# A change to a kernel

A Trainium2 kernel in raw Bass. Each change is traced through the code before it is run; then its result is given, and at the end why.

## The inputs

From the reference program:

~~~python
D_MODEL = 2048
BATCH = 1
SEQ = 512
DEPTH = 1
SB_HEADS = 8
SB_HEAD_DIM = 128
SB_WIDTH = SB_HEADS * SB_HEAD_DIM
SB_BLOCK = 128
HG_HEADS = 8
HG_KEY_DIM = 128
HG_VAL_DIM = 128
HG_K_WIDTH = HG_HEADS * HG_KEY_DIM
HG_V_WIDTH = HG_HEADS * HG_VAL_DIM
HG_CHUNK = 64
IN_COLS = 3 * SB_WIDTH + 2 * HG_K_WIDTH + 2 * HG_V_WIDTH + 2 * D_MODEL
D_FF = 5632
CONV_WIDTH = 3
EPS = 1e-6
kernel_name = "hybrid_stickbreaking_hgrn2_convffn"
_drawn_inputs = setup_inputs
def setup_inputs(seed: int = 0) -> dict:
    key = jax.random.key(seed)
    ks = jax.random.split(key, 16)
    f32 = jnp.float32
    nrm = lambda k, shape, s: jax.random.normal(k, shape, f32) * s
    return {
        "x": nrm(ks[0], (BATCH, SEQ, D_MODEL), 1.0),
        "g_mix": 1.0 + nrm(ks[1], (DEPTH, D_MODEL), 0.02),
        "w_in": nrm(ks[2], (DEPTH, D_MODEL, IN_COLS), D_MODEL ** -0.5),
        "g_q": 1.0 + nrm(ks[3], (DEPTH, SB_HEAD_DIM), 0.02),
        "g_k": 1.0 + nrm(ks[4], (DEPTH, SB_HEAD_DIM), 0.02),
        "lb_logits": nrm(ks[5], (DEPTH + 1, HG_K_WIDTH), 0.5),
        "g_hg_out": 1.0 + nrm(ks[6], (DEPTH, HG_VAL_DIM), 0.02),
        "p_a": nrm(ks[7], (DEPTH, SB_WIDTH, D_MODEL), SB_WIDTH ** -0.5),
        "p_b": nrm(ks[8], (DEPTH, HG_V_WIDTH, D_MODEL), HG_V_WIDTH ** -0.5),
        "w_o": nrm(ks[9], (DEPTH, D_MODEL, D_MODEL), D_MODEL ** -0.5),
        "g_ffn": 1.0 + nrm(ks[10], (DEPTH, D_MODEL), 0.02),
        "w_up": nrm(ks[11], (DEPTH, D_MODEL, 2 * D_FF), D_MODEL ** -0.5),
        "conv_w": nrm(ks[12], (DEPTH, CONV_WIDTH, 2 * D_FF), CONV_WIDTH ** -0.5),
        "conv_b": nrm(ks[13], (DEPTH, 2 * D_FF), 0.02),
        "w_down": nrm(ks[14], (DEPTH, D_FF, D_MODEL), D_FF ** -0.5),
    }
def setup_inputs(seed=0):
    import zlib
    import numpy as np
    out = dict(_drawn_inputs(seed))
    spreads = {}
    factors = {'g_mix': 4.102,
     'g_q': 28.393,
     'g_k': 26.674,
     'lb_logits': 2.908,
     'g_hg_out': 8.0,
     'g_ffn': 13.263,
     'conv_b': 13.085}
    for name, (base, spread) in spreads.items():
        noise = np.random.default_rng([zlib.crc32(name.encode()), seed]).standard_normal(out[name].shape)
        drawn = base * np.exp(spread * noise) if base else spread * noise
        out[name] = __import__('jax').numpy.asarray(drawn.astype(out[name].dtype))
    for name, factor in factors.items():
        out[name] = (out[name] * factor).astype(out[name].dtype)
    return out
~~~

## The kernel

This version passes the check below. Parts that the changes do not touch are left out, as marked.

~~~python
import numpy as np
import concourse.bass as bass
from concourse import mybir
F32 = mybir.dt.float32
F32R = mybir.dt.float32r
I32 = mybir.dt.int32
ALU = mybir.AluOpType
ACT = mybir.ActivationFunctionType
P = 128
SEQ = 512
DM = 2048
KT = DM // P
# ... lines 13 to 17 left out
MASKED = -(2.0 ** 100)
UK = 8
UC = UK * P
WSLOTS = 4
LEAD = 2
NB = SEQ // P
SUB = [2, 8, 32]
VC4 = 192
STAGE4 = SEQ + NB * VC4
HEAD_UNITS = 14
HEAD_TILES = 7
HEADS_PER_BODY = 2
BODY1 = HEADS_PER_BODY * HEAD_UNITS
UNITS1 = HEADS * HEAD_UNITS
UNITS2 = 2 * KT
UNITS3 = 2 * KT
GROUP = 4
GATES = 2 * KT
GATE_TILES = 8
GATE_PAIRS = (GATES - GATE_TILES) // 2
PAIR_SLOTS = GATE_PAIRS * (KT // 2)
START_G = UNITS1
START_P = START_G + 2 * GATE_TILES
START2 = START_P + PAIR_SLOTS
RAWS, PLACES = 3, 3
FOURTH = 11
START3 = START2 + UNITS2
START4 = START3 + UNITS3
HALF = SEQ // 2
KP = KT // 2
CYCLE = KP + GROUP
RING = 6
SC = 4 * P
WC = 7 * P
GROUPS_F = [[0, 1]] + [list(range(4 * g + 2, 4 * g + 6)) for g in range(10)] + [[FT - 2, FT - 1]]
STAGES, END_STAGES, END = 2, 8, 168
LAST = 2
XS = [(0, 1), (1, 2), (2, 3), (3, 4)] + [(k, k + 2) for k in range(4, KT, 2)]
WARM, HALVED = 14, 3
ROUNDED = 2
def feed_forward_slots():
    def whole(c, g):
        nonlocal d
        d += 1
        return (c, d - 1, GROUPS_F[g], True, True)
    slots, d = [], 0
    for f in range(FT):
        slots += [("up", f, kp) for kp in range(KP)]
        if 2 <= f < 6:
            slots += [("down", [whole(c, 0), whole(c + 1, 0)]) for c in range(4 * (f - 2), 4 * (f - 1), 2)]
        elif f >= 6:
            slots += [("down", [whole(c, (f - 2) // 4)]) for c in range((f - 2) % 4 * 4, (f - 2) % 4 * 4 + 4)]
    def pair(c):
        nonlocal d
        d += 2
        return [("down", [(c, d - 2, GROUPS_F[10], True, False)]),
                ("down", [(c, d - 2, GROUPS_F[11], False, True), (c + 1, d - 1, GROUPS_F[11], True, False)]),
                ("down", [(c + 1, d - 1, GROUPS_F[10], False, True)])]
    slots += pair(8)
    slots += [("down", [whole(c, 11), whole(c + 1, 11)]) for c in range(0, 8, 2)]
    return slots + pair(10) + pair(12) + pair(14)
TABLE = feed_forward_slots()
SLOTS = len(TABLE)
NPRE, NGATE, BATCH = 24, PAIR_SLOTS // 2, 12
LANES = 3
UPS = [sum(t[0] == "up" for t in TABLE[NPRE:n]) for n in range(SLOTS + 1)]
START_F = [TABLE.index(("up", f, 0)) for f in range(FT)]
assert [t[1] for t in TABLE[:NPRE]] == [f for f in range(3) for _ in range(KP)] and NPRE % RING == 0
assert SLOTS == 528
DOWNS = sorted((d, c) for t in TABLE if t[0] == "down" for c, d, _, _, last in t[1] if last)
assert END == min(part[1] for t in TABLE[START_F[-1] + CYCLE:] for part in t[1])
assert [d for d, c in DOWNS] == list(range((len(GROUPS_F) - 1) * KT + 8))
S4, A12, A22, A11, S1, S3, S2 = range(7)
B21, B22, B11, T1, T3, T2, T4 = range(7)
PRODUCTS = [(A11, B11, 0, 0), (S2, T2, 0, 1), (A12, B21, 1, 0), (S4, B22, 1, 1),
            (A22, T4, 2, 0), (S1, T1, 2, 1), (S3, T3, 3, 0)]
DVE_STEPS4 = 7
WIDE = 7
WIDE_PRODUCTS = [(A11, B11), (S2, T2), (S3, T3), (A22, T4), (S1, T1), (A12, B21), (S4, B22)]
EARLY = 3
# ... lines 98 to 103 stand in the diff
ROW = [0, 512, 896, 1152, 1280]
P_MIX, P_FFN, P_CONV = 0, KT, 2 * KT
P_LB0 = P_CONV + 2 * FT * 4
P_LB1 = P_LB0 + HEADS
P_GQ = P_LB1 + HEADS
P_GK, P_GH = P_GQ + 1, P_GQ + 2
NPAR = P_GQ + 3
EXP_LN_SET, SIGMOID_SET = 6, 2
SUMSQ = [{2: "q", 4: "k", 21: "out"}, {6: "q", 7: "k", 21: "out"}]
T_UNITS = [5, 6, 8, 10, 11, 12, 14]
def raw_place(j):
    return j % RAWS if j < FOURTH else (3, 2, 0, 1)[(j - FOURTH) % 4]
def raw_loads(j):
    return sum(raw_place(i) == raw_place(j) for i in range(j + 1))
class Steps:
    def __init__(self, eng, sem):
        self.eng, self.sem, self.base, self.n = eng, sem, 0, 0
    def did(self, ins):
        ins.then_inc(self.sem, 1)
        self.n += 1
    def wait(self, back=0):
        self.eng.wait_ge(self.sem, self.base + (self.n - back))
def build_program(nc, x_t, wstream, wgates, wslots, wfirst, params, out_t):
    gates_dram = nc.dram_tensor("gates_scratch", (KT, 2, P, SEQ), F32, kind="Internal").ap()
    sums_dram = nc.dram_tensor("sums_scratch", (NGATE + NPRE, P, WC), F32, kind="Internal").ap()
    base = (nc.sbuf_base + 63) // 64 * 64
    T = SEQ * 4
    def sb(name, cols, at, dt=F32):
        return nc.alloc_sbuf_tensor_at(name, [P, cols], dt, offset=base + at)
    w_raw = [sb(f"w_raw{j}", UC, 8 * UC * j) for j in range(WSLOTS)]
    w_lo = [sb(f"w_lo{j}", UC, 8 * UC * j, F32R) for j in range(WSLOTS)]
    w_hi = [sb(f"w_hi{j}", UC, 8 * UC * j + 4 * UC, F32R) for j in range(WSLOTS)]
    g_raw = [sb(f"g_raw{j}", WC, 4 * WC * j) for j in range(RAWS)]
    g_hi = [sb(f"g_hi{j}", WC, 4 * WC * (RAWS + 2 * j), F32R) for j in range(PLACES)]
    g_lo = [sb(f"g_lo{j}", WC, 4 * WC * (RAWS + 2 * j + 1), F32R) for j in range(PLACES)]
    assert 4 * WC * (RAWS + 2 * PLACES) <= 8 * WSLOTS * UC
    R1 = 12 * WSLOTS * UC
    R2 = R1 + 2 * KT * T
    R3 = R2 + KT * T
    R4 = R3 + KT * T
    u_both = sb("u_both", 2 * KT * SEQ, R1, F32R)
    u_hi, u_lo = u_both[:, 0:KT * SEQ], u_both[:, KT * SEQ:2 * KT * SEQ]
    m_hi = sb("m_hi", KT * SEQ, R1, F32R)
    m_raw = sb("m_raw", KT * SEQ, R1 + KT * T)
    m_lo = sb("m_lo", KT * SEQ, R1 + KT * T, F32R)
    x_in = sb("x_in", KT * SEQ, R2)
    y_raw = sb("y_raw", KT * SEQ, R2)
    y_lo = sb("y_lo", KT * SEQ, R2, F32R)
    x_sq = sb("x_sq", KT * SEQ, R3)
    y_hi = sb("y_hi", KT * SEQ, R3, F32R)
    NZ = ROW[4]
    za = sb("za", NZ, R3)
    SP = NZ + 3 * P
    OWN = [4 * P, 0, 10 * P, 9 * P]
    sp = sb("sp", SP, R3 + 4 * NZ)
    sp_lo = sb("sp_lo", SP, R3 + 4 * NZ, F32R)
    sp_hi = sb("sp_hi", SP, R3 + 4 * NZ + 4 * SP, F32R)
    assert 13 * P == SP and 4 * NZ + 8 * SP <= 12 * NZ + 4 * (SEQ + 2 * P)
    xl = sb("xl", len(SUB) * STAGE4, R3)
    assert len(SUB) * STAGE4 <= 3 * NZ
    at = R3 + 12 * NZ
    NP = SEQ + SEQ // 2
    prod, prod_lo = sb("prod", NP, 32 * 1024), sb("prod_lo", NP, 32 * 1024, F32R)
    prod_hi = sb("prod_hi", NP, 32 * 1024 + 4 * NP, F32R)
    qn_hi, qn_lo = sb("qn_hi", SEQ, 32 * 1024, F32R), sb("qn_lo", SEQ, 32 * 1024 + T, F32R)
    kn_hi, kn_lo = (sb(n, 2 * P, 32 * 1024 + 2 * T + j * 8 * P, F32R) for j, n in enumerate(("kn_hi", "kn_lo")))
    assert 2 * T + 16 * P <= 8 * NP
    S = sb("S", NB * SEQ, at)
    cq = sb("cq", 6 * P, at + NB * T)
    kc = sb("kc", SEQ, at + NB * T + 4 * 6 * P)
    pre = sb("pre", SEQ, at + NB * T + 4 * 6 * P + T)
    suf = sb("suf", SEQ, at + NB * T + 4 * 6 * P + 2 * T)
    assert at + NB * T + 4 * 6 * P + 3 * T <= R4
    tile = [R4 + j * T for j in range(12)]
    qn, kn, v_in, v_tok = (sb(n, SEQ, tile[j]) for j, n in enumerate(("qn", "kn", "v_in", "v_tok")))
    sq, ms, rs, tmp, r_tok, og = (sb(n, SEQ, tile[4 + j]) for j, n in
                                  enumerate(("sq", "ms", "rs", "tmp", "r_tok", "og")))
    TOP = ROW[2]
    S_hi, S_lo = sb("S_hi", TOP, 40 * 1024, F32R), sb("S_lo", TOP, 40 * 1024 + 4 * TOP, F32R)
    v_hi2, v_lo2 = sb("v_hi2", 2 * P, 40 * 1024 + 8 * TOP, F32R), sb("v_lo2", 2 * P, tile[3], F32R)
# ... lines 184 to 260 left out
    tile_out = sem("tile_out")
# ... lines 262 to 284 left out
    gw_step, gw_sums, gate_step = sem("gw_step"), sem("gw_sums"), sem("gate_step")
# ... lines 286 to 310 left out
    def cols(t, j, n=SEQ):
        return t[:, bass.ds(j * n, n)] if not isinstance(j, int) else t[:, j * n:(j + 1) * n]
    def col(t, j):
        return t[:, bass.ds(j, 1)] if not isinstance(j, int) else t[:, j:j + 1]
# ... lines 315 to 341 left out
    def own_blocks(t):
        a = t[:, 4 * P:4 * P + 1]
        first = bass.AP(tensor=a.tensor, offset=a.offset, ap=[list(a.ap[0]), [3 * P, 2], [1, 2 * P]])
        return (first, 2 * P), (blocks_at(t, 0, 3 * P, NB), P), (blocks_at(t, 10 * P, 2 * P, 2), P)
# ... lines 346 to 393 left out
    with nc.Block() as block:
        @block.sync
        def _(sp_):
            def load_unit(n, slot):
                sp_.dma_start(w_raw[slot][:, :], wstream[n, :, :]
                              if isinstance(n, int) else wstream[bass.ds(n, 1), :, :]
                              .rearrange("o p c -> (o p) c")).then_inc(w_in_slot[slot], 16)
            def load_slot(n, ring):
                sp_.dma_start(w4_raw[ring][:, 0:SC], wslots[n, :, :]
                              if isinstance(n, int) else wslots[bass.ds(n, 1), :, :]
# ... lines 404 to 430 left out
            for j in range(PAIR_SLOTS):
# ... lines 432 to 443 left out
            for slot in range(WSLOTS):
                if slot == 0:
                    sp_.wait_ge(w_ready, START2 - 1)
                else:
                    sp_.wait_ge(w_ready, START2)
                    sp_.wait_ge(unit_done, START2 + slot + 1)
                load_unit(START_P + slot, slot)
            with sp_.Fori(START2 // WSLOTS + 1, START4 // WSLOTS) as r:
                for slot in range(WSLOTS):
                    sp_.wait_ge(unit_done, r * WSLOTS + (slot + 1))
                    load_unit(r * WSLOTS + (slot - PAIR_SLOTS), slot)
# ... lines 455 to 482 left out
        def _(pool):
# ... lines 484 to 535 left out
            def load_gates(c, j):
                src = gates_dram[c, :, :, :] if isinstance(c, int) else \
# ... lines 538 to 584 left out
        def _(act):
# ... lines 586 to 590 left out
            def split_ahead(start, i, body, p):
                q = p + LEAD
                before = PAIR_SLOTS if start >= START_P else 0
                if isinstance(i, int):
                    n = start + i * body + q
                    if WSLOTS + 1 < n < START4:
                        split_hi(n, n % WSLOTS, 16 * ((n - before) // WSLOTS + 1))
                else:
                    assert start % WSLOTS == 0 and body % WSLOTS == 0
                    split_hi(i * body + (start + q), q % WSLOTS,
                             i * (16 * body // WSLOTS) + 16 * ((start + q - before) // WSLOTS + 1))
# ... lines 602 to 725 left out
                if p == 16 + late:
                    act.wait_ge(lev_done, per(2, 2))
                    act.activation(S[:, P:SEQ], Z[2][:, 0:3 * P], ACT.Copy)
                    act.activation(S[:, SEQ + 2 * P:2 * SEQ], Z[3][:, 0:2 * P], ACT.Copy)
                    act.activation(S[:, 2 * SEQ + 3 * P:3 * SEQ], Z[3][:, 2 * P:3 * P],
                                   ACT.Copy).then_inc(cross_ready, 1)
                if p == 18 + late:
                    act.wait_ge(sel_ready, per(2, 2))
                    for b in range(2):
                        ins = act.activation(S_hi[:, ROW[b]:ROW[b + 1]], S[:, b * SEQ + b * P:(b + 1) * SEQ],
                                             ACT.Copy)
                    ins.then_inc(S_hi_ready, 1)
                if p == 19 + late:
                    act.wait_ge(mix_done, per(2, 2))
                    act.activation(cols(y_raw, per(1, HEADS)), misc_b[:, :], ACT.Copy)
                if p == 20:
                    squares_of(misc_b[:, :])
                if p == 21:
                    inv_sqrt_start(ms_ready, nth("out"), rs_ready)
            def phase1_body(i):
                for hh in range(HEADS_PER_BODY):
                    for p in range(HEAD_UNITS):
                        early = i == 0 and hh == 1
                        if not (early and p in (3, 5)):
                            split_ahead(0, i, BODY1, hh * HEAD_UNITS + p)
                        if early and p in (2, 4):
                            split_ahead(0, i, BODY1, hh * HEAD_UNITS + p + 1)
                        if not i == hh == 0:
                            head_steps(i, hh - 1, HEAD_UNITS + p)
                        head_steps(i, hh, p)
            for i in range(HEADS // HEADS_PER_BODY):
                phase1_body(i)
            def gate_hi(j):
                if j % 2 == 0:
                    act.wait_ge(g_raw_in[raw_place(j)], 16 * raw_loads(j))
                else:
                    act.wait_ge(gw_sums, j // 2 + 1)
                act.wait_ge(unit_done, WSLOTS + START_P + ((-1, 0, 0)[j] if j < PLACES else j - PLACES + 1))
                act.activation(g_hi[j % PLACES][:, :], g_raw[raw_place(j)][:, :], ACT.Copy).then_inc(w_hi_ready, 1)
            def gate_copy(k):
                act.wait_ge(gate_step, GATE_STEPS * k)
                for c, b in enumerate(gate_banks(k)):
                    if c < 6:
                        act.wait_ge(early_done, 6 * k + c + 1)
                    else:
                        act.wait_ge(unit_done, gate_unit(k))
                    act.activation(g_parts.rearrange("p (a x) -> p a x", a=2)[:, :, 2 * c * SEQ + HALF:2 * c * SEQ + SEQ],
                                   bank[b].rearrange("p (a c) -> p a c", a=2), ACT.Copy).then_inc(p1_ready, 1)
            def high_sums(kp):
                act.wait_ge(t_ready, kp + 1)
                act.activation(t_hi[kp][:, :], t_raw[:, :], ACT.Copy).then_inc(t_hi_ready, 1)
            YC = GROUP * SEQ
            def y_high(c):
                if c == 0:
                    steps.wait()
                if c == 2:
                    act.wait_ge(yb_ready, HEADS)
                act.wait_ge(unit_done, gate_unit(GATE_PAIRS - 2) + c + 1)
                act.activation(y_hi[:, c * YC:(c + 1) * YC], y_raw[:, c * YC:(c + 1) * YC],
                               ACT.Copy).then_inc(y_hi_ready, 1)
            for u in range(2 * GATE_TILES):
                if u + LEAD < 2 * GATE_TILES:
                    split_ahead(START_G, 0, 0, u)
                if u == 2 * GATE_TILES - 1:
                    gate_hi(0)
                if u == 0:
                    load_tables(EXP_LN_SET)
                head_steps(HEADS // HEADS_PER_BODY, -1, HEAD_UNITS + u)
                if u in T_UNITS:
                    high_sums(T_UNITS.index(u))
            for j in range(PAIR_SLOTS):
                if j == 0:
                    gate_hi(1)
                if j + 2 < PAIR_SLOTS:
                    gate_hi(j + 2)
                else:
                    if j + 2 == PAIR_SLOTS:
                        act.wait_ge(w_ready, START2)
                    split_ahead(START_P, 0, 0, j)
                if j % KP == KP - 1 and j // KP < WIDE_PAIRS:
# ... lines 806 to 813 stand in the diff
                    for p in range(2):
                        split_ahead(START2, i, 2 * 2, 2 * c + p)
                        if p == 0:
                            act.wait_ge(gate_in[c], i * 16 + 16)
                            act.activation(g_in[c][:, :], g_in[c][:, :], ACT.Sigmoid).then_inc(gate_sig, 1)
                        if p == 1:
                            act.wait_ge(m_raw_ready, i * 2 + (c + 1))
                            act.activation(cols(m_hi, i * 2 + c), cols(m_raw, i * 2 + c),
                                           ACT.Copy).then_inc(m_hi_ready, 1)
            def tile3(c):
                i = c // 2
                act.wait_ge(tile_out, 2 + TILES3 + c + 1)
                if c % 2 == 0 and i >= 3:
                    act.wait_ge(v_ready, i - 2)
                at_ = SEQ * (1 - c % 2)
                act.activation(v_raw[i % 3][:, at_:at_ + SEQ], hb[c % 2][:, :], ACT.Copy,
                               scale=col(par, P_FFN + c)).then_inc(v_raw_ready, 1)
                act.activation(sq[:, :], hb[c % 2][:, :], ACT.Square).then_inc(h_sq_ready, 1)
            def hi_kp(i):
                act.wait_ge(t_ready, KP + i + 1)
                act.activation(v_hi[i][:, 0:3 * HALF], v_raw[i % 3][:, 0:3 * HALF], ACT.Copy)
                act.activation(v_hi[i][:, 3 * HALF:VC], t_raw[:, :], ACT.Copy).then_inc(v_hi_ready, 1)
            def hi_slot(n):
                if exists(n):
                    at_, ring, loads = place(n)
                    if is_up(n) and not summed(n):
                        act.wait_ge(w4_sums, sums_before(n) + 1)
                    else:
                        act.wait_ge(w4_in[ring], loads * 16)
                    width = WC if is_up(n) else SC
                    act.activation(w4_hi[ring][:, 0:width], w4_raw[ring][:, 0:width], ACT.Copy).then_inc(w4_hi_ready, 1)
            for i in range(KP - 1):
                for p in range(4):
                    split_ahead(START3, i, 4, p)
                    if p == 0 and 0 < i < 6:
                        hi_kp(i - 1)
                    if p % 2 == 1:
                        tile3(2 * i + p // 2)
            split_ahead(START3, KP - 1, 4, 0)
            split_ahead(START3, KP - 1, 4, 1)
            act.wait_ge(unit_done, WSLOTS + START4 - 2)
            hi_kp(5)
            hi_slot(0)
            hi_kp(6)
            hi_slot(1)
            tile3(KT - 2)
            hi_slot(2)
            def p1_copy(n, f):
                act.wait_ge(slot_done, place(n)[0] - n_since(n, f))
                if f > 1:
                    act.wait_ge(first_out, 1)
                    act.wait_ge(up_out, (f - 1))
                elif f > 0:
                    act.wait_ge(up_out, 1)
                b0 = 4 * (f == 1)
                act.activation(g_sum[:, 0:HALF], bank[b0][:, 0:HALF], ACT.Copy).then_inc(p1_ready, 1)
            def low_halves(f, late):
                if late:
                    act.wait_ge(slot_done, START_F[f] + KP)
                    act.wait_ge(s_raw_ready, f)
                    act.activation(part_list(late_sum, 4), bank_halves(EARLY, 7, 1),
                                   ACT.Copy).then_inc(low_copied, 1)
                else:
                    act.wait_ge(early_done, 6 * WIDE_PAIRS + f - WIDE + 1)
                    act.wait_ge(up_out, f - 1)
                    act.activation(part_list(early_sum, EARLY), bank_halves(0, EARLY, 1),
                                   ACT.Copy).then_inc(low_copied, 1)
            def n_since(n, f):
                return n - (START_F[f] + KP)
            def conv_term(n, f, which):
                fn = f
                act.wait_ge(a_ready, fn * 2 + (which + 1))
                if f > 0:
                    act.wait_ge(s_raw_ready, fn)
                at_ = fn * 4 + (P_CONV + 4 * FT * which)
                act.activation((y_gate, y_val)[which][:, :], a_pad[which][:, PAD:PAD + SEQ], ACT.Identity,
                               scale=col(par, at_ + 2), bias=col(par, at_ + 3)).then_inc(conv_start, 1)
            def silu(n, f):
                act.wait_ge(conv_ready, (f + 1))
                act.activation(y_gate[:, :], y_gate[:, :], ACT.Silu).then_inc(silu_ready, 1)
# ... lines 894 to 988 left out
        def _(dve):
# ... lines 990 to 994 left out
            def split_ahead(start, i, body, p):
                q = p + LEAD
                if isinstance(i, int):
                    n = start + i * body + q
                    if WSLOTS + 1 < n < START4:
                        split_lo(n, n % WSLOTS)
                else:
                    split_lo(i * body + (start + q), q % WSLOTS)
# ... lines 1003 to 1326 left out
            def phase1_body(i):
                for hh in range(HEADS_PER_BODY):
                    for p in range(HEAD_UNITS):
# ... lines 1330 to 1337 left out
                        split_ahead(0, i, BODY1, hh * HEAD_UNITS + p)
# ... lines 1339 to 1371 left out
                dve.tensor_tensor(t_lo[kp][:, :], t_raw[:, :], t_hi[kp][:, :].bitcast(F32),
                                  ALU.subtract).then_inc(t_kp_ready, 1)
            def gate_sums(j):
                w, u = g_raw[raw_place(j)], j // 2
                dve.wait_ge(g_raw_in[raw_place(j)], 16 * raw_loads(j))
                dve.tensor_tensor(blocks(w, S1, 2).rearrange("p (a c) -> p a c", a=2),
                                  blocks(w, 0).unsqueeze(1).broadcast_to((P, 2, P)),
                                  blocks(w, A22, 2).rearrange("p (a c) -> p a c", a=2),
                                  ALU.add).then_inc(gw_step, 1)
                dve.wait_ge(gw_step, u * 2 + 1)
                dve.tensor_tensor(blocks(w, S2), blocks(w, S1), blocks(w, A11), ALU.add).then_inc(gw_step, 1)
                dve.wait_ge(gw_step, u * 2 + 2)
                dve.tensor_tensor(blocks(w, S4), blocks(w, A12), blocks(w, S2), ALU.add).then_inc(gw_sums, 1)
            def gate_lo(j):
                dve.wait_ge(w_hi_ready, START_P + j + 1)
                dve.tensor_tensor(g_lo[j % PLACES][:, :], g_raw[raw_place(j)][:, :],
                                  g_hi[j % PLACES][:, :].bitcast(F32), ALU.subtract).then_inc(w_ready, 1)
            def wide_early(k):
                dve.wait_ge(p1_ready, gate_copies(k) + EARLY)
                dve.tensor_tensor(gate_high(0, EARLY), gate_high(0, EARLY), gate_low(0, EARLY),
                                  ALU.add).then_inc(gate_step, 1)
            def wide_late(k):
                dve.wait_ge(p1_ready, gate_copies(k) + 7)
                dve.tensor_tensor(gate_high(EARLY, 7 - EARLY), gate_high(EARLY, 7 - EARLY), gate_low(EARLY, 7 - EARLY),
                                  ALU.add).then_inc(gate_step, 1)
            def wide_step(k):
                dve.wait_ge(gate_step, GATE_STEPS * k + 1)
                dve.tensor_tensor(gate_low(0), gate_high(1), gate_high(0), ALU.subtract).then_inc(gate_step, 1)
            def wide_pair(k, q):
                done, stores = GATE_STEPS * k, 16 * ((GATE_TILES + 2 * k) // 2)
                two = lambda t: t.rearrange("p (a c) -> p a c", a=2)
                if q == 1:
                    dve.wait_ge(gate_step, done + 3)
                    dve.tensor_tensor(gate_low(1), gate_low(0), gate_high(2), ALU.subtract).then_inc(gate_step, 1)
                    dve.scalar_tensor_tensor(out=gate_high(1), in0=gate_high(4), scalar=-1.0, in1=gate_low(0),
                                             op0=ALU.mult, op1=ALU.subtract).then_inc(gate_step, 1)
                    dve.wait_ge(gate_stored[1], stores)
                    dve.wait_ge(gate_step, done + 4)
                    dve.tensor_tensor(two(g_out[1][:, :]), gate_low(1).unsqueeze(1).broadcast_to((P, 2, HALF)),
                                      gate_high(3, 2), ALU.add).then_inc(gate_step, 1)
                if q == 2:
                    dve.wait_ge(gate_stored[0], stores)
                    dve.wait_ge(gate_step, done + 5)
                    dve.tensor_tensor(two(g_out[0][:, :]), gate_high(5, 2), gate_high(0, 2),
                                      ALU.add).then_inc(gate_step, 1)
                if q > 1:
                    dve.wait_ge(gate_step, done + (7, 6)[q - 2])
                    dve.tensor_tensor(g_out[q - 2][:, :], g_out[q - 2][:, :], r_tok[:, :],
                                      ALU.mult).then_inc(tile_out, 1)
            YC = GROUP * SEQ
            def y_low(c):
                dve.wait_ge(y_hi_ready, c + 1)
                dve.tensor_tensor(y_lo[:, c * YC:(c + 1) * YC], y_raw[:, c * YC:(c + 1) * YC],
                                  y_hi[:, c * YC:(c + 1) * YC].bitcast(F32), ALU.subtract).then_inc(y_ready, 1)
            for u in range(2 * GATE_TILES):
                if u in T_UNITS:
                    kp = T_UNITS.index(u)
                    u_whole(kp)
                    if kp > 0:
                        low_sums(kp - 1)
                    u_sums(kp)
                if u == T_UNITS[-1] + 1:
                    low_sums(KP - 2)
                if u + LEAD < 2 * GATE_TILES:
                    split_ahead(START_G, 0, 0, u)
                if u == 2 * GATE_TILES - 2:
                    gate_sums(1)
                if u == 2 * GATE_TILES - 1:
                    gate_lo(0)
                head_steps(HEADS // HEADS_PER_BODY, -1, HEAD_UNITS + u)
                if u > 0 and u % 2 == 0:
                    gate_tile(u // 2 - 1)
            for j in range(PAIR_SLOTS):
                if j == 0:
                    gate_lo(1)
                k, q = j // KP - 1, j % KP
                first = j + 3 < PAIR_SLOTS and (q == KP - 2 or (k >= 0 and q == 0))
                if k >= 0 and q == 0:
                    wide_early(k)
                if first:
# ... lines 1452 to 1457 stand in the diff
                    split_lo(START_P + j + 2, (j + 2) % WSLOTS)
                if k >= 0 and q == 0:
                    wide_step(k)
                if j + 3 < PAIR_SLOTS and j % 2 == 0 and not first:
                    gate_sums(j + 3)
                if k >= 0 and 0 < q < 4:
                    wide_pair(k, q)
                if j == 0:
                    gate_tile(GATE_TILES - 1)
                    u_whole(KP - 1)
                if j == 2:
                    u_sums(KP - 1)
                if j == 4:
# ... lines 1471 to 1485 stand in the diff
                            for q in range(1, 4):
                                wide_pair(GATE_PAIRS - 1, q)
                        g = g_in[c][:, p * SEQ:(p + 1) * SEQ]
                        if p == 0:
                            dve.wait_ge(gate_sig, i * 2 + (c + 1))
                        dve.wait_ge(unit_done, i * 4 + (WSLOTS + START2 + 2 * c + p + 1))
                        dve.tensor_tensor((tmp, og)[p][:, :], bank[BANKS2[2 * c + p]][:, :], g,
                                          ALU.mult).then_inc(tile_out, 1)
                        if p == 1:
                            mr = cols(m_raw, i * 2 + c)
                            dve.wait_ge(tile_out, i * 4 + (2 + TILES2 + 2 * c + 2))
                            dve.tensor_tensor(mr, tmp[:, :], og[:, :], ALU.add).then_inc(m_raw_ready, 1)
                            dve.wait_ge(m_hi_ready, i * 2 + (c + 1))
                            dve.wait_ge(m_raw_ready, i * 2 + (c + 1))
                            dve.tensor_tensor(cols(m_lo, i * 2 + c), mr, cols(m_hi, i * 2 + c).bitcast(F32),
                                              ALU.subtract).then_inc(m_ready, 1)
            two_branches(0)
            with dve.Fori(1, KT // 2) as i:
                two_branches(i)
            steps.did(dve.memset(og[:, :], 0.0))
            steps.wait()
            acc0 = steps.n
            def tile3(c):
                j, i = c % 2, c // 2
                done = START3 + 2 * c + 2 if i < KP - 1 else START4 - 1 + j
                dve.wait_ge(xr_in[j], 16 * i + 16)
                if i > 0:
                    dve.wait_ge(h_stored[j], 16 * i)
                dve.wait_ge(unit_done, WSLOTS + done)
                dve.tensor_tensor(hb[j][:, :], bank[BANKS3[j]][:, :], xr[j][:, :], ALU.add).then_inc(tile_out, 1)
                dve.wait_ge(h_sq_ready, c + 1)
                steps.wait()
                steps.did(dve.tensor_tensor(og[:, :], og[:, :], sq[:, :], ALU.add))
            def t_sums(i):
                v = v_raw[i % 3]
                dve.wait_ge(v_raw_ready, 2 * i + 2)
                if i > 0:
                    dve.wait_ge(v_ready, i)
                dve.tensor_tensor(part(t_raw, 0), part(v, 3), part(v, 2), ALU.subtract).then_inc(t_step, 1)
                dve.tensor_tensor(part(t_raw, 1), part(v, 1), part(v, 3), ALU.subtract)
                dve.wait_ge(t_step, 2 * KP + 2 * i + 1)
                dve.tensor_tensor(part(t_raw, 2), part(v, 1), part(t_raw, 0), ALU.subtract).then_inc(t_step, 1)
                dve.wait_ge(t_step, 2 * KP + 2 * i + 2)
                dve.tensor_tensor(part(t_raw, 3), part(v, 0), part(t_raw, 2), ALU.subtract).then_inc(t_ready, 1)
            def lo_kp(i):
                dve.wait_ge(v_hi_ready, i + 1)
                dve.tensor_tensor(part(v_lo[i], 0, 3), part(v_raw[i % 3], 0, 3), part(v_hi[i], 0, 3).bitcast(F32),
                                  ALU.subtract)
                dve.tensor_tensor(part(v_lo[i], 3, 4), t_raw[:, :], part(v_hi[i], 3, 4).bitcast(F32),
                                  ALU.subtract).then_inc(v_ready, 1)
            def sums(n):
                if not exists(n) or not is_up(n) or summed(n):
                    return
                both = n >= START_F[WIDE]
                if both and n % 2:
                    return
                at_, ring, loads = place(n)
                u, k = sums_before(n), ring % 2
                w = w4_two[ring // 2][:, :].rearrange("p (s c) -> p s c", s=2)
                w = w if both else w[:, k:k + 1, :]
                m = 1 + both
                def two(j):
                    return w[:, :, j * P:(j + 1) * P]
                def two_by_two(j):
                    return w[:, :, j * P:(j + 2) * P].rearrange("p s (a c) -> p s a c", a=2)
                for i in range(m):
                    dve.wait_ge(w4_in[ring + i], loads * 16)
                dve.tensor_tensor(two_by_two(S1), two(0).unsqueeze(2).broadcast_to((P, m, 2, P)),
                                  two_by_two(A22), ALU.add).then_inc(w4_step, 1)
                dve.wait_ge(w4_step, u * 2 + 1)
                dve.tensor_tensor(two(S2), two(S1), two(A11), ALU.add).then_inc(w4_step, 1)
                dve.wait_ge(w4_step, u * 2 + 2)
                dve.tensor_tensor(two(S4), two(A12), two(S2), ALU.add).then_inc(w4_sums, 1)
            def lo_slot(n):
                if exists(n):
                    at_, ring, loads = place(n)
                    width = WC if is_up(n) else SC
                    dve.wait_ge(w4_hi_ready, at_ + 1)
                    dve.tensor_tensor(w4_lo[ring][:, 0:width], w4_raw[ring][:, 0:width],
                                      w4_hi[ring][:, 0:width].bitcast(F32), ALU.subtract).then_inc(w4_ready, 1)
            for i in range(KP - 1):
                for p in range(4):
                    split_ahead(START3, i, 4, p)
# ... lines 1569 to 1574 left out
            split_ahead(START3, KP - 1, 4, 0)
            split_ahead(START3, KP - 1, 4, 1)
# ... lines 1577 to 1782 left out
        def _(pe):
            pe.sem_inc(unit_done, WSLOTS)
            def three(out, slot, kk, hi, lo, first, last):
                wh = w_hi[slot][:, kk * P:(kk + 1) * P]
                wl = w_lo[slot][:, kk * P:(kk + 1) * P]
                nc.tensor.matmul(out, wh, hi, start=first, stop=False)
                nc.tensor.matmul(out, wh, lo, start=False, stop=False)
                return nc.tensor.matmul(out, wl, hi, start=False, stop=last)
            def unit(n, slot, b, hi, lo, k0, first, last, ready=None, step=None, middle=None, at_=UK // 2):
                pe.wait_ge(w_ready, n + 1)
                for kk in range(UK):
# ... lines 1794 to 1797 left out
                    ins = three(bank[b][:, :], slot, kk, cols(hi, k0 + kk), cols(lo, k0 + kk),
                                first and kk == 0, last and kk == UK - 1)
                ins.then_inc(unit_done, 1)
            def first_products(n, kk0, kk1):
                b, k0, first, last = n % 2, UK * (n // 2), n < 2, n >= 2
                for kk in range(kk0, kk1):
# ... lines 1804 to 1807 left out
                    nc.tensor.matmul(bank[b][:, :], wh, cols(u_hi, k), start=first and kk == 0, stop=False)
# ... lines 1809 to 2032 left out
            def first_y_unit(p):
                out = bank[BANKS2[p]][:, :]
                block = lambda t, kk: t[p][:, kk * P:(kk + 1) * P]
                pe.wait_ge(w_hi_ready, START2 + p + 1)
# ... lines 2037 to 2044 left out
                pe.wait_ge(w_ready, START2 + p + 1)
# ... lines 2046 to 2048 left out
            for j in range(PAIR_SLOTS):
# ... lines 2050 to 2056 left out
            for p in range(2, 4):
                pe.wait_ge(p1_ready, last_copies + 4 + p)
                unit(START2 + p, p, BANKS2[p], y_hi, y_lo, UK * (p % 2), True, True, y_ready, GROUP)
            with pe.Fori(1, KT // 2) as i:
                for p in range(4):
                    pe.wait_ge(tile_out, i * 4 + (TILES2 + p - 1))
                    unit(i * 4 + (START2 + p), p, BANKS2[p], y_hi, y_lo, UK * (p % 2), True, True)
# ... lines 2064 to 2145 left out
            def in_halves(ring, at_, fs, first):
                for half in range(2):
                    here = slice(HALF * half, HALF * (half + 1))
                    out = bank[half][:, 0:HALF]
                    for kk, f in enumerate(fs, at_):
                        wh, wl = (t[ring][:, kk * P:(kk + 1) * P] for t in (w4_hi, w4_lo))
                        sh, sl = s_hi[f % 8][:, here], s_lo[f % 8][:, here]
                        nc.tensor.matmul(out, wh, sh, start=first and f == fs[0], stop=False)
                        nc.tensor.matmul(out, wh, sl, start=False, stop=False)
                        ins = nc.tensor.matmul(out, wl, sh, start=False, stop=not first and f == fs[-1])
                    if half == 0 and not first:
                        ins.then_inc(half_done, 1)
                return ins
            def down_slot(n):
# ... lines 2160 to 2163 left out
                for c, d, fs, first, last in entry(n)[1]:
                    pe.wait_ge(s_ready, fs[-1] + 1)
                    down_free(d)
                    if d == DOWNS[-1][0]:
                        pe.wait_ge(w4_ready, at_ + 1)
                        ins = in_halves(ring, kk, fs, first)
                        continue
                    out = down_bank(d)[:, :]
                    for k, f in enumerate(fs, kk):
                        wh = w4_hi[ring][:, k * P:(k + 1) * P]
                        nc.tensor.matmul(out, wh, s_hi[f % 8][:, :], start=first and f == fs[0], stop=False)
# ... lines 2175 to 2198 left out
def weight_stream(w_in, p_a, p_b, w_o):
    s = np.empty((START4 - PAIR_SLOTS, P, UC), np.float32)
# ... lines 2201 to 2215 left out
def gate_slots(w_in):
# ... lines 2217 to 2219 left out
    return np.concatenate([a21, a12, a22, a11], axis=-1).reshape(PAIR_SLOTS, P, SC)
# ... lines 2221 to 2263 left out
~~~

## The check

Each version is built for the chip and then run in the instruction-level simulator with its race detector on. The run must end, and the outputs must be finite and agree with the reference within bounds. A version can fail by a data race, a semaphore race, a deadlock, NaN or inf, wrong values, a read of memory that it has not written, or a refusal by the build. The simulator fills memory that was never written with NaN and refuses most reads of bytes that still belong to an earlier tile. The race detector takes semaphore waits and drains, with what follows from them, as order. Queue order serves between TensorE's matmuls and transposes, except in the row-tile case below; on another engine it does not order a compute instruction's write after an earlier compute instruction's read, whatever the distance. It also counts as data races, when nothing orders them, two engines on one PSUM bank and 32-partition quadrant, reads included; two matmuls from different row tiles of one tiling mode into one bank and quadrant; and two Pool instructions in which different Q7 cores both read or both write the same 16 partitions, the cores being counted from each operand's start partition. A wait on an engine's compute instruction covers its earlier compute instructions. Most reads of SBUF or PSUM bytes last written under another tensor's name are refused, padding included.

## Change 1, to the kernel above

~~~diff
--- before.py
+++ after.py
@@ -98,6 +98,7 @@
 WIDE_PAIRS = GATE_PAIRS
 SPLIT = 4
 GATE_STEPS = 7
+Y_SLOTS = [1, 3, 4, 5]
 TILES_G = HEADS * HEAD_TILES
 TILES2 = TILES_G + GATES
 TILES3 = TILES2 + 2 * KT
@@ -806,8 +807,8 @@
                     gate_copy(j // KP)
                 if j == 3:
                     high_sums(KP - 1)
-                if j > PAIR_SLOTS - KP and j % 2 == 1:
-                    y_high((j - (PAIR_SLOTS - KP)) // 2)
+                if j - (PAIR_SLOTS - KP) in Y_SLOTS:
+                    y_high(Y_SLOTS.index(j - (PAIR_SLOTS - KP)))
             load_tables(SIGMOID_SET)
             with act.Fori(0, KT // 2) as i:
                 for c in range(2):
@@ -1452,6 +1453,11 @@
                     gate_sums(j + 3)
                 if k >= 0 and q == 0:
                     wide_late(k)
+                if j == PAIR_SLOTS - 2:
+                    y_low(1)
+                if j == PAIR_SLOTS - 1:
+                    y_low(2)
+                    y_low(3)
                 if j + 2 < PAIR_SLOTS:
                     gate_lo(j + 2)
                 else:
@@ -1471,15 +1477,11 @@
                     low_sums(KP - 1)
                 if j == PAIR_SLOTS - 3:
                     y_low(0)
-                if j == PAIR_SLOTS - 2:
-                    y_low(1)
-            y_low(2)
-            y_low(3)
             def two_branches(i):
                 for c in range(2):
                     for p in range(2):
                         split_ahead(START2, i, 2 * 2, 2 * c + p)
-                        if isinstance(i, int) and c == p == 0:
+                        if isinstance(i, int) and c == 0 and p == 1:
                             wide_early(GATE_PAIRS - 1)
                             wide_late(GATE_PAIRS - 1)
                             wide_step(GATE_PAIRS - 1)
~~~

### Trace

1. The hunks in order:
   - `Y_SLOTS = [1, 3, 4, 5]` is a new constant.
   - On ScalarE, `y_high(c)` moves within the pair-slot loop. It touches `y_raw`, `y_hi`, `y_hi_ready`.
   - On VectorE, `y_low(1)`, `y_low(2)` and `y_low(3)` go before `gate_lo`/`split_lo` at the last two slots.
   - Their old places, including two calls after the loop, are removed.
   - In `two_branches(0)`, the last gate pair's `wide_*` block moves from `c == p == 0` to `c == 0 and p == 1`. It touches `g_out`, `gate_step`, `tile_out`, `p1_ready`.

2. Constants: KT=16, KP=8, GATES=32, GATE_TILES=8, GATE_PAIRS=12, PAIR_SLOTS=96, so `PAIR_SLOTS - KP` is 88. Previously `y_high(0..3)` ran at j=89, 91, 93, 95; it now runs at 89, 91, 92, 93. The calls still come in the order 0, 1, 2, 3, so `y_hi_ready` keeps its meaning.

3. Does moving `y_high` overwrite anything still being read? Its wait `act.wait_ge(unit_done, gate_unit(GATE_PAIRS - 2) + c + 1)` travels with it, as does `yb_ready` for c=2. The body of `gate_unit` is left out, but the threshold per c is unchanged. The protection of `y_hi` therefore does not depend on the call's slot.

4. Can the move stall ScalarE against VectorE? At j=93, `gate_hi(95)` needs `gw_sums` >= 48, which comes from `gate_sums(95)` on VectorE at j=92. VectorE's `y_low(0)` at j=93 needs only `y_high(0)` from j=89. At j=94, `y_low(1)` needs j=91. At j=95, `y_low(2)` and `y_low(3)` need j=92 and j=93. ScalarE at j=94 waits for `w_ready` >= START2, reached by VectorE's `gate_lo(95)` at j=93, ahead of the new waits. No cycle is seen among these lines.

5. Are the new `y_low` places sound for data? Each waits for `y_hi_ready` >= c+1 and subtracts in place over R2, as before. The increments of `y_ready` stay in order 0..3. These suspicions close on `dve.wait_ge(y_hi_ready, c + 1)`.

6. Now the moved block. `wide_pair(11, q)` for q=2 and q=3 ends in `dve.tensor_tensor(g_out[q - 2]..., r_tok..., ALU.mult).then_inc(tile_out, 1)`. These are the completions of gate tiles 30 and 31. The branch product `(tmp, og)[p]` also ends in `.then_inc(tile_out, 1)`. Let X be the value of `tile_out` before `two_branches(0)`.
   - Old order: `g_out[0]` product gives X+1, `g_out[1]` product X+2, `tmp` product X+3, `og` product X+4.
   - New order: `tmp` product X+1, `g_out[0]` X+2, `g_out[1]` X+3, `og` X+4.

7. Do later counts still hold? For i=1, the PE wait `i * 4 + (TILES2 + p - 1)` is TILES2+3 at p=0, which is X+3 with X = TILES2. At X+3 the `tmp` product is already done. At p=1, X+4 is still the `og` product. VectorE's `2 + TILES2 + 2 * c + 2` = X+4 at c=0 also covers both products. These close, since the `tmp` product is already done at X+3 and the total of four is the same.

8. What about whoever stores `g_out` to `gates_dram`? The store lines are left out. The printed lines show the only signal after the final multiplication of each `g_out` to be its `tile_out` increment; `gate_step` marks the earlier addition, and `gate_stored` counts returned stores. A store counted for tile 30 is met at X+1, now given by the `tmp` product. At that point `wide_pair` has neither added into nor scaled `g_out[0]`. Tile 31, counted at X+2, is met by `g_out[0]`'s product while `g_out[1]` is not yet scaled. No store wait is altered in the diff.

9. Does anything else hold the store back? `wide_pair`'s `gate_stored` waits, 16*15 = 240, look back at earlier stores, and protect only against the previous contents. They do not make the new store wait for the new write. The DMA read and the VectorE writes are then unordered.

10. Could the run stop first? The p=0 product now waits for `gate_sig`, hence `gate_in[0]`, before the last tiles are made. If the first gate load is queued behind the last two stores, the store waits for X+1 while VectorE waits for the load: a cycle. The load's position is left out, so this stays possible. Gate 0 was stored long before and needs nothing from tiles 30 and 31.

11. Weighing: the y moves close. The reordering of `tile_out` gives two stores an increment that belongs to another product. A race on `g_out` is the forecast; a deadlock is the alternative if loads follow the stores.

Verdict before the run: it fails with a data race (chance of passing: 8 in 100).

### Result

The version failed with a data race.

~~~text
RaceCondition: Single-core race (core 0)
WRITE(g_out0_129) without proper synchronization with prior op READ(g_out0_129) that updates gate_stored0 to 256, but this WRITE only waited on gate_stored0 >= 240. The prior op is SDMA packets on SWDGE queue 0 (qPoolDynamic) engines 0,1,2,3,4,5,6,7,8,9,10,11,12,13,14,15 (#320 on engine 0).
Prior Instruction I-1421 :  PL DMACopy wait:S[tile_out]>=89 out=[dt.float32@gates_scratch_set+1966080:[[512, 128], [1, 512]]] in=[dt.float32@g_out0_129_set:[[512, 128], [1, 512]]] queue=qPoolDynamic mode=Copy oob_is_err=True cce_op=AluOpType.bypass single_packet=False ant_dge_precooked=False  update:S[gate_stored0]+=16
Current Instruction I-9210 : DVE TensorTensor wait:S[gate_step]>=82 out=[dt.float32@g_out0_129_set:[[512, 128], [1, 512]]] in=[dt.float32@g_parts_128_set+5376:[[16384, 128], [1024, 2], [1, 256]], dt.float32@g_parts_128_set+256:[[16384, 128], [1024, 2], [1, 256]]] op=AluOpType.add  update:S[gate_step]++1
~~~

## Trying a fix

Step 8 found this: the Pool store's `tile_out` >= 89 is X+1, met by the `tmp` product, so I-9210's write of `g_out0` is unordered with that store. Both `g_out` products must increment first; the moved condition alone is the fault, so only it returns; the y moves stay.

~~~diff
--- before.py
+++ after.py
@@ -1482,5 +1482,5 @@
                     for p in range(2):
                         split_ahead(START2, i, 2 * 2, 2 * c + p)
-                        if isinstance(i, int) and c == 0 and p == 1:
+                        if isinstance(i, int) and c == p == 0:
                             wide_early(GATE_PAIRS - 1)
                             wide_late(GATE_PAIRS - 1)
~~~

With the block before the `tmp` product, `tile_out` reaches 89 and 90 by the two `g_out` products and 91 and 92 by `tmp` and `og`, so each store waits for its own tile. The y moves stay; VectorE had already passed them in order when the race was raised. The remaining risk is a fault later in the run that the race hid, which looks small, since each y wait keeps its count. Chance of passing: 94 in 100.

The patched version passed the check.

The pass confirms that the block's old place closes the race. This cures the fault, and gives up the `tmp` product's place ahead of the last gate pair. The patched version differs from the first kernel only by the y moves, so its pass covers them together, though not each hunk alone; it was not run on a chip. The try's "must increment first" is too strict: in the moved order, store waits of X+2 for tile 30 and X+3 for tile 31 would also cover the two `g_out` products, but the store lines are left out and no run tried this. That the second store waits for 90 rests on left-out lines, so "each store waits for its own tile" is likely for tile 31.

## Why change 1 failed

A wait for a count names no instruction. It protects a tile only while the count cannot be reached without an increment from the tile's own last write, or from an instruction ordered after that write. Before the change VectorE's program order gave this: the last pair's `g_out` products came ahead of both branch products.

A chip would be harmed (not run): by the Trainium skill's DMA page, semaphore waits are made by the issuing sequencer before dispatch, so the store could carry stale or half-made values.

The trace in hindsight. The forecast was right. Steps 6 and 8 decided it. The printed wait, 89, confirms the store threshold that step 8 inferred without the left-out store lines. Step 9's 240 matches the message, and its unordered pair is the one reported.

Step 10's cycle was a guess about left-out load lines. The result settles it: the store passed 89, which only the `tmp` product could supply, and that product follows the `gate_sig` wait, so the load had come. The loss of tile 31 at X+2 is likely but unnamed by the message; the patched version restores that order too.

To carry over. When a block that increments a shared counting semaphore moves past another increment on the same engine, list which instruction gives each value before and after, and check every consumer that waits for a value in between, not only the total.
